# A change to a kernel

A Trainium2 kernel in raw Bass. Each change is traced through the code before it is run; then its result is given, and at the end why.

## The inputs

From the reference program:

~~~python
D_MODEL = 1024
BATCH = 1
SEQ = 512
DEPTH = 2
N_HEADS = 16
N_KV_HEADS = 4
HEAD_DIM = 64
GROUP = N_HEADS // N_KV_HEADS
ATTN_WIDTH = N_HEADS * HEAD_DIM
KV_WIDTH = N_KV_HEADS * HEAD_DIM
WINDOW = 128
BLOCK = 128
ATTN_IN = 2 * ATTN_WIDTH + 2 * KV_WIDTH
POOL_WIDTH = D_MODEL
POOL_WINDOWS = (2, 4, 8, 16)
N_POOL_GROUPS = len(POOL_WINDOWS)
POOL_GC = POOL_WIDTH // N_POOL_GROUPS
POOL_IN = 2 * POOL_WIDTH
N_MIXERS = 2
N_A = (DEPTH + 1) // 2
N_B = DEPTH // 2
EPS = 1e-6
CHUNK = 64
Q_BLOCK = 128
ROPE_THETA = 10000.0
SB_HEAD_DIM = 64
SB_WIDTH = D_MODEL // 2
SB_HEADS = SB_WIDTH // SB_HEAD_DIM
DF_HEAD_DIM = 64
DF_WIDTH = D_MODEL - SB_WIDTH
DF_HEADS = DF_WIDTH // (2 * DF_HEAD_DIM)
MIX_WIDTH = SB_WIDTH + DF_WIDTH
PROJ_WIDTH = 3 * SB_WIDTH + 3 * DF_WIDTH
D_FF = 4 * D_MODEL
_drawn_inputs = setup_inputs
def setup_inputs(seed=0):
    out = dict(first_inputs(seed))
    for name, value in second_inputs(seed + 1).items():
        if name != "x":
            out[name + "_2"] = value
    return out
def setup_inputs(seed=0):
    import zlib
    import numpy as np
    out = dict(_drawn_inputs(seed))
    spreads = {}
    factors = {'attn_sinks': 8.0,
     'attn_norm_2': 4.056,
     'subln_norm_2': 7.766,
     'lam_q2_2': 8.0,
     'mlp_norm_2': 3.682,
     'final_norm_2': 2.845}
    for name, (base, spread) in spreads.items():
        noise = np.random.default_rng([zlib.crc32(name.encode()), seed]).standard_normal(out[name].shape)
        drawn = base * np.exp(spread * noise) if base else spread * noise
        out[name] = __import__('jax').numpy.asarray(drawn.astype(out[name].dtype))
    for name, factor in factors.items():
        out[name] = (out[name] * factor).astype(out[name].dtype)
    return out
~~~

## The kernel

This version passes the check below. Parts that the changes do not touch are left out, as marked.

~~~python
import math
from contextlib import ExitStack
import concourse.bass as bass
from concourse import mybir
F32 = mybir.dt.float32
F32R = mybir.dt.float32r
BF16 = mybir.dt.bfloat16
ALU = mybir.AluOpType
ACT = mybir.ActivationFunctionType
P = 128
EPS = 1e-6
NEG = -1e30
# ... lines 13 to 16 left out
        before = self.n.get(name, 0)
        self.n[name] = before + k
        return before
def make_plan(depth):
    tally = Tally()
    def slot(kind, j, results, **more):
        return dict(kind=kind, j=j, t=tally.take("t"), r=tally.take("r", results), n=results, steps=[], **more)
    def use_in_place(step):
# ... lines 25 to 34 left out
        elif k in ("sb_pv", "sb_o", "df_sq"):
            step["o"] = step["of"]["o"]
        return step
    def use(**step):
        return use_in_place(step)
    plan = {}
    tally.take("r", 8)
    attn = [slot("k", j, 1) for j in range(2)] + [slot("v", j, 2) for j in range(2)]
    attn += [slot("q", j, 1) for j in range(8)] + [slot("z", j, 1) for j in range(8)]
    attn += [slot("out", j, 1) for j in range(8)]
# ... lines 45 to 51 stand in the diff
                attn[6 + i]["steps"].append(use(op=op, pair=pair))
    pool = [slot("pu", j, 1) for j in range(8)] + [slot("pz", j, 1) for j in range(8)]
    pool += [slot("mix", j, 4) for j in range(2)] + [slot("out", j, 1) for j in range(8)]
    plan["pool"] = pool
    for s in pool:
        s["operand"] = "M" if s["kind"] == "mix" else "X"
    pool[0]["steps"].append(use(op="stat"))
    for l in range(depth):
# ... lines 60 to 76 left out
        for d in range(4):
            first = 4 * (5 + 3 * d)
# ... lines 79 to 85 left out
        for p in range(4):
            first = 4 * (18 + 2 * p)
# ... lines 88 to 103 left out
def build(nc, x, norm_g, attn_w_in, attn_sinks, attn_w_out, pool_w_in, pool_w_mix, pool_scale,
          pool_w_out, final_g, w_in_2, w_o_2, attn_norm_2, subln_norm_2, lam_q1_2, lam_k1_2,
          lam_q2_2, lam_k2_2, mlp_norm_2, w_ff1_2, w_ff2_2, final_norm_2, rope_table, out):
    S, D = x.shape[1], x.shape[2]
    KT = D // P
    NB = S // P
    DEPTH = w_in_2.shape[0]
# ... lines 111 to 114 left out
    NS = S + NB
# ... lines 116 to 119 left out
    ORD = {3: 0, 2: 1, 0: 2, 1: 3}
    POOL_LOW = {0: range(18, 26), 1: range(18, 26)}
    G_NORM, G_FINAL, G_SCALE, G_ATTN, G_MLP, G_LAST, G_SUB = 0, 16, 24, 32, 48, 64, 72
    GROWS = G_SUB + DEPTH
    G_MID = GROWS
    with ExitStack() as ctx:
        def sb(name, shape, dt=F32, c=ctx):
            return c.enter_context(nc.sbuf_tensor(name, shape, dt))
        def sem(name):
            return ctx.enter_context(nc.semaphore(name))
        xT = sb("xT", [P, KT, S])
        XH, XL = sb("XH", [P, KT, S], F32R), sb("XL", [P, KT, S], F32R)
        MH, ML = sb("MH", [P, KT, S], F32R), sb("ML", [P, KT, S], F32R)
        operands = {"X": (XH, XL), "M": (MH, ML)}
        raw = sb("raw", [P, 2, KT * 256])
        WH, WL = sb("WH", [P, 4, KT * P], F32R), sb("WL", [P, 4, KT * P], F32R)
# ... lines 136 to 141 left out
        gain = sb("gain", [P, GROWS + KT])
        sink = sb("sink", [P, 16])
        lamw = sb("lamw", [P, 64])
        lamd = sb("lamd", [P, 2 * DEPTH])
        lame = sb("lame", [P, 2 * DEPTH])
        neglam = sb("neglam", [P, DEPTH])
        sq = sb("sq", [P, 2, S])
        acc = sb("acc", [P, S])
        rstd, res_rstd, nt = sb("rstd", [P, NS]), sb("res_rstd", [P, NS]), sb("nt", [P, NS])
        small = sb("small", [P, 64])
        tb = sb("tb", [P, 2, S])
        lamv = tb[:, 0, 0:4 * DEPTH * 64].rearrange("p (v n) -> p v n", v=4)
        U = ctx.enter_context(nc.psum_tensor("U", [P, 2, 512], F32))
        Z = ctx.enter_context(nc.psum_tensor("Z", [P, 2048], F32))
        T = ctx.enter_context(nc.psum_tensor("T", [P, 512], F32))
        O = ctx.enter_context(nc.psum_tensor("O", [P, 512], F32))
# ... lines 158 to 161 left out
        kd = sb("kd", [P, 4, S], c=a0)
        v0 = sb("v0", [P, NB, 256], c=a0)
# ... lines 164 to 182 left out
        xf = sb("xf", [P, KT, S], c=a3)
        yrow = sb("yrow", [P, NB, D], c=a3)
        a3.close()
        in_landed, gains_landed, par_landed = sem("in_landed"), sem("gains_landed"), sem("par_landed")
        raw_landed = [sem("raw_landed0"), sem("raw_landed1")]
        cs_landed = sem("cs_landed")
        hi_done, lo_done, lo_pool_done = sem("hi_done"), sem("lo_done"), sem("lo_pool_done")
        psum_done, result_taken = sem("psum_done"), sem("result_taken")
        const_f, const_ready = sem("const_f"), sem("const_ready")
        gain_done, gain_ready = sem("gain_done"), sem("gain_ready")
        lam_dot, lam_exp = sem("lam_dot"), sem("lam_exp")
# ... lines 194 to 199 stand in the diff
        p0_done, p0_free = sem("p0_done"), sem("p0_free")
        o_done, o_free = sem("o_done"), sem("o_free")
        negm_ready, exp_done, probs_ready = sem("negm_ready"), sem("exp_done"), sem("probs_ready")
        sigmoid_ready, zo_ready = sem("sigmoid_ready"), sem("zo_ready")
        product_ready, pair_ready = sem("product_ready"), sem("pair_ready")
        rope_shifted = sem("rope_shifted")
        df_weights_ready, sub_squares_ready = sem("df_weights_ready"), sem("sub_squares_ready")
        sub_ms_ready, sub_rsqrt_ready, df_out_ready = sem("sub_ms_ready"), sem("sub_rsqrt_ready"), sem("df_out_ready")
        sb_guarded, sb_summed = sem("sb_guarded"), sem("sb_summed")
        softplus_ready, sb_logs_ready, sb_weights_ready = sem("softplus_ready"), sem("sb_logs_ready"), sem("sb_weights_ready")
        relu_squared = sem("relu_squared")
        dve_step, act_step = sem("dve_step"), sem("act_step")
        y_done, y_dve, y_act = sem("y_done"), sem("y_dve"), sem("y_act")
        stored = sem("stored")
        freed, wo_tiles = {}, set()
        for name, part in plan.items():
# ... lines 216 to 220 left out
            elif name[0] == "ff":
                for i in range(16 * BLOCKS):
                    freed[part[0] + i] = part[1] + i + 1
        all_steps = [st for n, part in plan.items() if n in ("attn", "pool") or n[0] == "layer" for s in part for st in s["steps"]]
        all_stats = [st for st in all_steps if st["op"] == "stat"] + [p for n, p in plan.items() if "stat" in n or "stat" in n[0]]
        all_stats.sort(key=lambda st: st["zd"])
        NORMS = 3 + 2 * DEPTH
        MID = 2
        squares = [KT * (2 if s == MID else 1) for s in range(NORMS)]
        sums = [n - (s == NORMS - 1) for s, n in enumerate(squares)]
        swa_t_of = {st["pair"]: st for st in all_steps if st["op"] == "swa_t"}
        def raw_view(t):
            k = 4 if t in wo_tiles else 8
            n = 4 * 256 // k
            return raw[:, t // 2 % 2, :].rearrange("p (k n) -> p k n", k=k)[:, :, n * (t % 2):n * (t % 2) + n], k
# ... lines 236 to 242 stand in the diff
            w = P if n == 0 else 256
            c = P if n == 0 else 256 * (n % 2)
            if n < 2:
                return Z[:, 1024 * head + c:1024 * head + c + w]
            return Z[:, 1024 * head + 512 + c:1024 * head + 512 + c + w]
        def swa_part(head, n):
            return (896 * head, 896 * head + P) if n == 0 else (896 * head + 256 * n - P, 896 * head + 256 * n + P)
        def swa_round(i):
            return 512 * i, min(512 * i + 512, 2 * 896)
        pool_tiles = [plan["layer", l][at]["t"] + 2 for l in range(DEPTH) for at in POOL_LOW[l]]
        last_round, second_round = ({(l, st["p"]): st for l in range(DEPTH) for s in plan["layer", l] for st in s["steps"]
                                     if st["op"] == "sb_qk" and st["i"] == i} for i in (2, 1))
        def round_of(st):
            return 3 * st.get("d", st.get("p")) + st["i"]
# ... lines 257 to 273 left out
        def wait_low(engine, t):
            if t in pool_tiles:
                engine.wait_ge(lo_pool_done, pool_tiles.index(t) + 1)
            else:
                engine.wait_ge(lo_done, lo_count(t))
# ... lines 279 to 284 left out
        def pair_sources():
# ... lines 286 to 293 left out
            for l in range(DEPTH):
                w = w_in_2[l]
                dfq, sbq, third = 1536, 0, 512
                pairs = []
# ... lines 298 to 311 left out
        common = [(sink[:], attn_sinks[0].partition_broadcast(P))]
# ... lines 313 to 316 left out
        def _(sp):
            for half in range(2):
                c = slice(D // 2 * half, D // 2 * (half + 1))
                sp.dma_start(xin[:, :, c], x[0][:, c].rearrange("(s p) n -> p s n", p=P)).then_inc(in_landed, 16)
                if half == 0:
                    for dst, src in gains[4:]:
                        sp.dma_start(dst, src).then_inc(gains_landed, 16)
            pairs, layers = pair_sources()
            def load(p, src, phase, parity):
                if phase is not None:
                    if isinstance(phase, int):
                        wait_low(sp, phase)
                    else:
                        sp.wait_ge(lo_done, phase)
                k = src.shape[1]
# ... lines 332 to 340 stand in the diff
            for l in range(DEPTH):
                for src in layers[l]:
                    load(p, src, 2 * p - 3, p % 2)
                    p += 1
                with sp.Fori(0, BLOCKS) as b:
                    for i in range(8):
                        if i < 4:
                            src = w_ff1_2[l][:, bass.ds(b * D + 256 * i, 256)].rearrange("(k p) n -> p k n", p=P)
                        else:
                            c = 256 * (i - 4)
                            src = w_ff2_2[l][bass.ds(b * D, D), c:c + 256].rearrange("(k p) n -> p k n", p=P)
                        load(None, src, b * 16 + lo_count(2 * (p + i) - 3), (p + i) % 2)
                p += 8 * BLOCKS
            for m in range(2 * NB):
                n, c = m % NB, slice(512 * (m // NB), 512 * (m // NB) + 512)
                sp.wait_ge(y_act if m % 2 else y_dve, m // 2 + 1)
                sp.dma_start(out[0, n * P:(n + 1) * P, c], yrow[:, n, c]).then_inc(stored, 16)
            sp.wait_ge(stored, 16 * 2 * NB)
        @block.gpsimd
        def _(pool):
            g = nc.gpsimd
            def low_part(t):
                pool.wait_ge(raw_landed[t // 2 % 2], 16 * (t // 4 + 1))
                pool.wait_ge(hi_done, t + 1)
                pool.wait_ge(psum_done, freed[t - 4])
                src, shape = raw_view(t)
                g.tensor_tensor(w_slot(WL, t, shape), src, w_slot(WH, t, shape).bitcast(F32), ALU.subtract).then_inc(lo_pool_done, 1)
# ... lines 368 to 384 left out
            for s in range(NORMS):
                if s == 1:
                    for zs in [w for w in plan["attn"] if w["kind"] == "z"]:
                        pool.wait_ge(result_taken, zs["r"] + 1)
# ... lines 389 to 391 left out
                if s == 2:
                    for us in [w for w in plan["pool"] if w["kind"] == "pu"]:
                        j = us["j"]
                        pool.wait_ge(result_taken, us["r"] + 1)
                        if j >= 2:
                            pool.wait_ge(product_ready, 8 + j - 1)
                        g.tensor_tensor(pad[:, 2 + j % 2, PAD:], pad[:, j % 2, PAD:], pad[:, j % 2, PAD - 1:PAD + S - 1],
                                        ALU.add).then_inc(pair_ready, 1)
# ... lines 400 to 410 left out
                if s in (2, 4):
                    before = [w for w in plan["pool"] if w["kind"] == "out"][0]["r"] if s == 2 else plan["ff", 0][1]
                    pool.wait_ge(result_taken, before)
# ... lines 414 to 416 left out
                for i in range(sums[s]):
                    pool.wait_ge(sq_ready, n + 1)
                    dst = acc_mid if s == MID and i % 2 else acc
                    ahead = 2 if s == MID else 1
                    if i < ahead:
                        g.tensor_scalar(dst[:], sq[:, n % 2, :], EPS * D / P if dst is acc else 0.0, None, ALU.add).then_inc(acc_done, 1)
                    else:
                        pool.wait_ge(acc_done, n + 1 - ahead)
                        g.tensor_tensor(dst[:], dst[:], sq[:, n % 2, :], ALU.add).then_inc(acc_done, 1)
                    n += 1
        @block.scalar
        def _(act):
            a = nc.scalar
            loop_r = [0]
            count = dict(step=0, sq=0, negm=0)
            def after(ins):
                count["step"] += 1
                ins.then_inc(act_step, 1)
                act.wait_ge(act_step, count["step"])
            def conv(t, loop=None):
                if loop is None:
                    if t >= LAST_T:
                        return
                    act.wait_ge(raw_landed[t // 2 % 2], 16 * (t // 4 + 1))
                    if t >= 4:
                        act.wait_ge(psum_done, freed[t - 4])
                else:
                    act.wait_ge(raw_landed[t // 2 % 2], loop * 64 + 16 * (t // 4 + 1))
# ... lines 445 to 455 stand in the diff
                    if n >= 2:
                        act.wait_ge(acc_done, n - 1)
                    kw = dict(scale=gain[:, G_FINAL + kt:G_FINAL + kt + 1]) if i else {}
                    a.activation(sq[:, n % 2, :], xT[:, kt, :], ACT.Square, **kw).then_inc(sq_ready, 1)
                    count["sq"] += 1
            def stat(st, c0=0):
                act.wait_ge(z_done, st["zd"] + 1)
                c1 = NS if st.get("columns") else S
                y = (res_rstd if st.get("res") else rstd)[:, c0:c1]
                after(a.activation(y, Z[:, c0:c1], ACT.Ln))
                a.activation(y, y, ACT.Exp, scale=-0.5).then_inc(rsqrt_ready, 1)
            def mh(src, j, dst=None, **kw):
                a.activation((dst or MH)[:, j, :], src, ACT.Copy, **kw).then_inc(second_hi_ready, 1)
            def sigmoid(s):
                act.wait_ge(result_taken, s["r"] + 1)
# ... lines 471 to 473 left out
                a.activation(e, e, ACT.Exp, scale=-1.0).then_inc(sigmoid_ready, 1)
            def swa_exp(st):
                for i in range(2):
                    act.wait_ge(negm_ready, count["negm"] + 1)
# ... lines 478 to 483 left out
                    a.activation(small[:, 20 + b:24 + b], small[:, b:b + 4], ACT.Exp, bias=sink[:, h:h + 1]).then_inc(exp_done, 1)
            def swa_evict(st, i):
                c0, c1 = swa_round(i)
                act.wait_ge(p0_done, st["p0"] + i + 1)
                a.activation(pt0[:, c0:c1], T[:, 0:c1 - c0], ACT.Copy).then_inc(p0_free, 1)
            def swa_steps(s):
                by_op = {st["op"]: st for st in s["steps"]}
                if "swa_pv" in by_op:
                    st = by_op["swa_pv"]
                    act.wait_ge(o_done, st["o"] + 1)
                    a.activation(oraw[:, st["pair"], :], O[:], ACT.Copy).then_inc(o_free, 1)
# ... lines 495 to 500 left out
            def df_squares(st, l):
# ... lines 502 to 504 left out
                for n in range(NB):
                    i = a.activation(sq[:, 1, n * P:(n + 1) * P], O[:, n * P:(n + 1) * P], ACT.Square,
                                     scale=small[:, 24 + 2 * ORD[n]:25 + 2 * ORD[n]], accum_out=small[:, 40 + ORD[n]:41 + ORD[n]])
                i.then_inc(sub_squares_ready, 1)
            def df_rsqrt(st, l):
                act.wait_ge(sub_ms_ready, 4 * l + st["d"] + 1)
                after(a.activation(small[:, 52:56], small[:, 44:48], ACT.Ln))
                a.activation(small[:, 52:56], small[:, 52:56], ACT.Exp, scale=-0.5).then_inc(sub_rsqrt_ready, 1)
# ... lines 513 to 515 left out
            def df_exp(st):
                act.wait_ge(negm_ready, count["negm"] + 1)
# ... lines 518 to 538 left out
            def sb_evict(st):
                act.wait_ge(p0_done, st["p0"] + 1)
                if st["i"] < 4:
                    head, c0, cn = sb_t_part(st["i"])
                    a.activation(pt[:, head, c0:c0 + cn], T[:, 0:cn], ACT.Copy).then_inc(p0_free, 1)
                else:
                    a.activation(pt[:, :, 1024:1280], T[:].rearrange("p (h n) -> p h n", h=2), ACT.Copy).then_inc(p0_free, 1)
# ... lines 546 to 548 left out
            def shifted(s):
                if s["kind"] in ("dfk", "dfq"):
                    act.wait_ge(psum_done, s["r"] + 1)
                    act.wait_ge(result_taken, s["r"])
# ... lines 553 to 559 left out
            def layer_slot(s, l, before):
# ... lines 561 to 602 left out
                if qk:
                    conv(s["t"] + 2)
                for st in steps_of(s, "df_sq"):
                    df_squares(st, l)
                for st in steps_of(s, "df_sq"):
                    df_rsqrt(st, l)
                for st in qk[1:]:
                    df_exp(st)
# ... lines 611 to 628 stand in the diff
                swa_steps(s)
                if kind == "z":
                    if j:
                        act.wait_ge(product_ready, j)
                        mh(oraw[:, j - 1, :], j - 1)
                    sigmoid(s)
                    if j == 7:
                        act.wait_ge(product_ready, 8)
                        mh(oraw[:, 7, :], 7)
                if kind == "out":
                    prep(G_NORM + 8, j, s["r"])
            for s in plan["pool"]:
# ... lines 641 to 651 left out
                if kind == "mix":
# ... lines 653 to 655 left out
                    for i in range(4):
                        act.wait_ge(result_taken, s["r"] + i + 1)
# ... lines 658 to 660 left out
            for l in range(DEPTH):
# ... lines 662 to 669 left out
                def ff_block(b, first=False, last=False):
                    for i in range(16):
# ... lines 672 to 675 left out
                        if i < 8:
                            act.wait_ge(result_taken, b * 16 + (r0 + i + 1))
                            a.activation(sq[:, i % 2, :], tb[:, i % 2, :], ACT.Square).then_inc(relu_squared, 1)
                            a.activation(XH[:, i, :], tb[:, i % 2, :], ACT.Square).then_inc(second_hi_ready, 1)
# ... lines 680 to 687 left out
            for m in range(1, 2 * NB, 2):
                n, c = m % NB, 512 * (m // NB)
                act.wait_ge(y_done, m + 1)
                a.activation(yrow[:, n, c:c + 512], y_bank(m), ACT.Copy, scale=rstd[:, S + n:S + n + 1]).then_inc(y_act, 1)
        @block.vector
        def _(dve):
            v = nc.vector
            loop_r = [0]
            count = dict(step=0, xh=0, mh=0, stat=0, usq=0)
            def after(ins):
                count["step"] += 1
                ins.then_inc(dve_step, 1)
                dve.wait_ge(dve_step, count["step"])
            def conv(t, loop=None):
                if loop is None:
                    if t >= LAST_T:
                        return
                    dve.wait_ge(raw_landed[t // 2 % 2], 16 * (t // 4 + 1))
                    dve.wait_ge(hi_done, t + 1)
                    if t >= 4:
                        dve.wait_ge(psum_done, freed[t - 4])
                else:
                    dve.wait_ge(raw_landed[t // 2 % 2], loop * 64 + 16 * (t // 4 + 1))
                    dve.wait_ge(hi_done, loop * 16 + (t + 1))
                    dve.wait_ge(psum_done, loop * 16 + (loop_r[0] + t - 3))
                src, shape = raw_view(t)
                v.tensor_tensor(w_slot(WL, t, shape), src, w_slot(WH, t, shape).bitcast(F32), ALU.subtract).then_inc(lo_done, 1)
            def prep_lo(row, kt, to=(XH, XL)):
                count["xh"] += 1
                dve.wait_ge(normed_hi_ready, count["xh"])
                v.scalar_tensor_tensor(out=to[1][:, kt, :], in0=xT[:, kt, :], scalar=gain[:, row + kt:row + kt + 1],
                                       in1=to[0][:, kt, :].bitcast(F32), op0=ALU.mult, op1=ALU.subtract).then_inc(normed_ready, 1)
            def stat(st, c0=0):
                count["stat"] += 1
                dve.wait_ge(z_done, st["zd"] + 1)
                dve.wait_ge(rsqrt_ready, count["stat"])
                c1 = NS if st.get("columns") else S
                y, t = (res_rstd if st.get("res") else rstd)[:, c0:c1], nt[:, c0:c1]
                after(v.scalar_tensor_tensor(out=t, in0=y, scalar=-0.5, in1=y, op0=ALU.mult, op1=ALU.mult))
                v.tensor_tensor(t, t, Z[:, c0:c1], ALU.mult).then_inc(z_free, 1)
                dve.wait_ge(z_free, st["z"] + 1)
                i = v.scalar_tensor_tensor(out=y, in0=t, scalar=1.5, in1=y, op0=ALU.add, op1=ALU.mult)
                if c0 == 0 and not st.get("res"):
                    after(i)
                else:
                    i.then_inc(rstd_done, 1)
            def result(r, loop=None):
                if loop is None:
                    dve.wait_ge(psum_done, r + 1)
                    if r:
                        dve.wait_ge(result_taken, r)
                else:
                    dve.wait_ge(psum_done, loop * 16 + (r + 1))
                    dve.wait_ge(result_taken, loop * 16 + r)
                return U[:, r % 2, :]
# ... lines 743 to 873 left out
            def sb_low(st):
                count["mh"] += 1
                dve.wait_ge(second_hi_ready, count["mh"])
                v.tensor_tensor(XL[:, st["p"], :], O[:], XH[:, st["p"], :].bitcast(F32), ALU.subtract).then_inc(second_ready, 1)
                dve.wait_ge(second_ready, count["mh"])
                dve.sem_inc(o_free, 1)
# ... lines 880 to 940 left out
                    sb_low(st)
            df_mix = {l: {i + 1: st["d"] for i, x in enumerate(plan["layer", l]) for st in x["steps"] if st["op"] == "df_qk" and st["i"] == 2}
                      for l in range(DEPTH)}
            t_last = {(st["op"], l, st.get("d", st.get("p"))): st["p0"] for l in range(DEPTH) for x in plan["layer", l]
                      for st in x["steps"] if st["op"] in ("df_t", "sb_t")}
            weights_read = {(l, d): t_last["df_t", l, d - 2] if d > 1 else t_last["sb_t", l - 1, 3] if l else 0
                            for l in range(DEPTH) for d in range(4)}
            dve.wait_ge(gain_done, 1)
# ... lines 949 to 971 stand in the diff
                if last:
                    dve.wait_ge(result_taken, r + 1)
            def gated(i):
                dve.wait_ge(sigmoid_ready, i + 1)
                dve.wait_ge(zo_ready, i + 1)
                v.tensor_tensor(oraw[:, i, :], sq[:, i % 2, :], oraw[:, i, :], ALU.mult).then_inc(product_ready, 1)
            def silu_scale(i):
                dve.wait_ge(sigmoid_ready, 8 + i + 1)
                after(v.scalar_tensor_tensor(out=sz[:, i, :], in0=tb[:, i % 2, :], scalar=gain[:, G_SCALE + i:G_SCALE + i + 1],
                                             in1=sq[:, i % 2, :], op0=ALU.mult, op1=ALU.mult))
            for s in plan["attn"]:
# ... lines 983 to 988 left out
                if kind == "z" and not s["steps"]:
                    tiles_before()
                swa_steps(s)
                if kind == "z" and s["steps"]:
                    tiles_before()
                ps = result(r)
                rb = rstd[:, 0:S]
                if kind == "k":
                    for g in range(2):
# ... lines 998 to 1024 stand in the diff
                    v.tensor_tensor(tb[:, j % 2, :], ps, rb, ALU.mult).then_inc(result_taken, 1)
                    if j == 7:
                        low(oraw[:, 6, :], 6)
                        gated(7)
                        dve.wait_ge(product_ready, 8)
                        low(oraw[:, 7, :], 7)
                elif kind == "out":
                    add_x(ps, j, True, r)
                    prep_lo(G_NORM + 8, j)
            def pooled(j):
# ... lines 1035 to 1038 left out
                src, sh = 2 + j % 2, 2
                while sh < w:
                    dst = 5 if src == 4 else 4
                    after(v.tensor_tensor(pad[:, dst, PAD:], pad[:, src, PAD:], pad[:, src, PAD - sh:PAD + S - sh], ALU.add))
                    src, sh = dst, 2 * sh
# ... lines 1044 to 1047 left out
                v.scalar_tensor_tensor(out=pf[:, j % 2, :], in0=pad[:, src, PAD:], scalar=1.0 / w, in1=u,
                                       op0=ALU.mult, op1=ALU.subtract).then_inc(product_ready, 1)
            after(v.memset(pad[:, :, 0:PAD], 0.0))
            for s in plan["pool"]:
# ... lines 1052 to 1063 left out
                ps = result(r)
                rb = rstd[:, 0:S]
                if kind == "pu":
                    v.tensor_tensor(pad[:, j % 2, PAD:], ps, rb, ALU.mult).then_inc(result_taken, 1)
                elif kind == "pz":
                    v.tensor_tensor(tb[:, j % 2, :], ps, rb, ALU.mult).then_inc(result_taken, 1)
                elif kind == "mix":
                    for i in range(4):
                        if i:
                            ps = result(r + i)
                        c = 2 * i + j
                        dve.wait_ge(second_ready, count["mh"])
                        v.tensor_tensor(tb[:, i % 2, :], ps, sz[:, c, :], ALU.mult).then_inc(result_taken, 1)
# ... lines 1077 to 1082 left out
                    dve.wait_ge(result_taken, r + 4)
# ... lines 1084 to 1090 left out
            def take(s, i, l):
# ... lines 1092 to 1095 left out
                ps = result(r + i)
                rb = rstd[:, 0:S]
                if kind in ("dfk", "dfq"):
                    dve.wait_ge(rope_shifted, rope_of[l, kind, j])
                    scale = 0.125 if kind == "dfq" else 1.0
# ... lines 1101 to 1105 left out
                elif kind == "sbq":
                    v.scalar_tensor_tensor(out=qk[kind][:, j, :], in0=ps, scalar=0.125, in1=rb, op0=ALU.mult, op1=ALU.mult).then_inc(result_taken, 1)
                elif kind in ("dfv", "sbv"):
                    n = 2 * (j % 2) + i
                    c = 256 * (j // 2)
                    v.tensor_scalar(qk[kind][:, n, c:c + 256], ps[:, 0:256], rstd[:, S + n:S + n + 1], None, ALU.mult).then_inc(result_taken, 1)
                elif kind == "wo":
                    if l == 0 and j == 0 and i == 0:
                        dve.wait_ge(xt_ready, KT)
                    kt = 2 * (j % 4) + i
# ... lines 1116 to 1132 left out
            for l in range(DEPTH):
# ... lines 1134 to 1144 left out
                def ff_block(b, first=False, last=False):
                    for i in range(16):
# ... lines 1147 to 1150 left out
                        ps = result(r0 + i, b)
                        if i < 8:
                            v.scalar_tensor_tensor(out=tb[:, i % 2, :], in0=ps, scalar=0.0, in1=rstd[:, 0:S], op0=ALU.max,
                                                   op1=ALU.mult).then_inc(result_taken, 1)
                            dve.wait_ge(relu_squared, b * 8 + (u0 + i + 1))
                            dve.wait_ge(second_hi_ready, b * 8 + (m0 + i + 1))
                            v.tensor_tensor(XL[:, i, :], sq[:, i % 2, :], XH[:, i, :].bitcast(F32), ALU.subtract).then_inc(second_ready, 1)
                        else:
                            kt = i - 8
# ... lines 1160 to 1162 left out
                            elif last:
                                v.tensor_scalar(xf[:, kt, :], xT[:, kt, :], gain[:, G_LAST + kt:G_LAST + kt + 1], None, ALU.mult).then_inc(xt_ready, 1)
                ff_block(0, first=True)
# ... lines 1166 to 1168 left out
                count["mh"] += 8 * BLOCKS
                count["usq"] += 8 * BLOCKS
            stat(plan["last_stat"], S)
            dve.wait_ge(rstd_done, 2)
            for m in range(0, 2 * NB, 2):
                n, c = m % NB, 512 * (m // NB)
                dve.wait_ge(y_done, m + 1)
                v.tensor_scalar(yrow[:, n, c:c + 512], y_bank(m), rstd[:, S + n:S + n + 1], None, ALU.mult).then_inc(y_dve, 1)
        @block.tensor
        def _(pe):
# ... lines 1179 to 1187 stand in the diff
                else:
                    pe.wait_ge(result_taken, loop * 16 + (r - 1))
                return U[:, r % 2, :]
            def three(o, wh, wl, xh, xl, first, last, **kw):
                mm(o, wl, xh, start=first, stop=False, **kw)
                mm(o, wh, xl, start=False, stop=False, **kw)
                return mm(o, wh, xh, start=False, stop=last, **kw)
            def tile_parts(s, kts=None, ready=None):
# ... lines 1196 to 1202 stand in the diff
                    if kind == "wo":
                        res, k0 = r + i // 2, 2 * (i % 2)
                        o = begin(res) if i % 2 == 0 else U[:, res % 2, :]
                        base = 0 if s["second"] else 4
                        for k in range(k0, k0 + 2):
                            if ready and i < 2:
                                pe.wait_ge(second_ready, ready[k])
                            c = slice(256 * k + P * (i // 2), 256 * k + P * (i // 2) + P)
                            last = three(o, WH[:, t % 4, c], WL[:, t % 4, c], a[:, base + k, :], al[:, base + k, :], k == 0, k == 3)
                        if i % 2:
                            last.then_inc(psum_done, 1)
                    elif kind == "mix":
# ... lines 1215 to 1219 left out
                        last.then_inc(psum_done, 1)
                    elif kind[-1] == "v":
# ... lines 1222 to 1234 left out
                        if i % 2:
                            last.then_inc(psum_done, 1)
                    else:
                        o = begin(r) if i == 0 else U[:, r % 2, :]
                        order = kts or list(range(8))
                        for k in order[2 * i:2 * i + 2]:
                            if ready:
                                pe.wait_ge(ready["sem"], ready[k])
                            c = slice(P * k, P * k + P)
                            last = three(o, WH[:, t % 4, c], WL[:, t % 4, c], a[:, k, :], al[:, k, :], k == order[0], k == order[7])
                        if i == 3:
                            last.then_inc(psum_done, 1)
                return [lambda i=i: part(i) for i in range(4)]
            def stat(st):
                if not st.get("res"):
                    pe.wait_ge(acc_done, sum(squares[:stats[0] + 1]))
                    stats[0] += 1
                if st["z"]:
                    pe.wait_ge(z_free, st["z"])
                terms = [(eps_w, acc), (mean_w, acc_mid)] if st.get("mid") else [(mean_w, acc)]
                for i, (w, x) in enumerate(terms):
                    last = mm(Z[:, 0:S], w[:], x[:], start=i == 0, stop=i == len(terms) - 1)
                for n in range(NB if st.get("columns") else 0):
                    for i, (w, x) in enumerate(terms):
                        last = mm(Z[:, 512 + n:513 + n], x[:, P * n:P * n + P], w[:, 0:1], start=i == 0, stop=i == len(terms) - 1)
                last.then_inc(z_done, 1)
# ... lines 1261 to 1263 left out
            nc.tensor.transpose(Z[:, 0:GROWS], grow[:], ident[0:GROWS, 0:GROWS]).then_inc(gain_done, 1)
            for kt in range(KT):
                pe.wait_ge(in_landed, 16 * (1 + kt // (KT // 2)))
# ... lines 1267 to 1270 left out
                i.then_inc(psum_done, 1)
            pe.wait_ge(gain_ready, 1)
            def swa_qk(st):
                j, g = st["pair"], st["pair"] // 2
                q = [s for s in plan["attn"] if s["kind"] == "q" and s["j"] == j][0]
                pe.wait_ge(result_taken, q["r"] + 1)
                pe.wait_ge(z_free, st["z"])
                for n in range(NB):
                    k0 = max(n - 1, 0) * P
# ... lines 1280 to 1304 left out
            for s in plan["attn"]:
                kind = s["kind"]
                ready = None
                if s["t"] == 0:
                    ready = {"sem": normed_ready, **{k: k + 1 for k in range(8)}}
                if kind == "out" and s["j"] == 0:
                    ready = {"sem": second_ready, **{k: k + 1 for k in range(8)}}
                parts = tile_parts(s, ready=ready)
                by_op = {st["op"]: st for st in s["steps"]}
                if "swa_pv" in by_op:
                    swa_pv(by_op["swa_pv"])
                next_qk = [st for x in plan["attn"] if x["t"] == s["t"] + 1 for st in x["steps"] if st["op"] == "swa_qk"]
                for i in range(4):
                    if "swa_t" in by_op:
                        swa_t(by_op["swa_t"], i)
# ... lines 1320 to 1329 stand in the diff
                if kind == "pu" and s["j"] == 0:
                    ready = {"sem": normed_ready, **{k: 8 + k + 1 for k in range(8)}}
                if kind == "mix" and s["j"] == 0:
                    pe.wait_ge(second_ready, 16)
                if kind == "out" and s["j"] == 0:
                    kts = [0, 2, 4, 6, 1, 3, 5, 7]
                    ready = {"sem": second_ready, **{c: 16 + n + 1 for n, c in enumerate(kts)}}
                for part in tile_parts(s, kts=kts, ready=ready):
                    part()
                for st in s["steps"]:
                    stat(st)
            def pair_slot(l, kind, j):
                return [s for s in plan["layer", l] if s["kind"] == kind and s["j"] == j][0]
            def df_scores(st, l):
                d, i = st["d"], st["i"]
                pe.wait_ge(result_taken, pair_slot(l, "dfq", d)["r"] + 1)
# ... lines 1346 to 1352 left out
            def sb_scores(st, l):
                p, i = st["p"], st["i"]
                pe.wait_ge(result_taken, pair_slot(l, "sbq", p)["r"] + 1)
# ... lines 1356 to 1385 left out
            def df_pv(st, l):
# ... lines 1387 to 1389 left out
                pe.wait_ge(result_taken, pair_slot(l, "dfv", 1 + 2 * (d // 2))["r"] + 2)
# ... lines 1391 to 1396 left out
            def sb_pv(st, l):
# ... lines 1398 to 1400 left out
                pe.wait_ge(result_taken, pair_slot(l, "sbv", 1 + 2 * (p // 2))["r"] + 2)
# ... lines 1402 to 1420 left out
                        ready = {"sem": normed_ready, **{k: 16 + 16 * l + k + 1 for k in range(8)}}
# ... lines 1422 to 1495 left out
def kernel(**inputs):
# ... lines 1497 to 1501 left out
    for name in INPUTS:
        a = np.ascontiguousarray(inputs[name])
        arrays["in_" + name] = a
        args.append(nc.dram_tensor("in_" + name, a.shape, mybir.dt.from_np(a.dtype), kind="ExternalInput").ap())
# ... lines 1506 to 1511 left out
    args.append(nc.dram_tensor("in_rope_table", table.shape, mybir.dt.float32, kind="ExternalInput").ap())
    args.append(nc.dram_tensor("out_x", inputs["x"].shape, mybir.dt.float32, kind="ExternalOutput").ap())
    build(nc, *args)
    return run(nc, [arrays], core_ids=[0]).results[0]["out_x"]
~~~

## The check

Each version is built for the chip and then run in the instruction-level simulator with its race detector on. The run must end, and the outputs must be finite and agree with the reference within bounds. A version can fail by a data race, a semaphore race, a deadlock, NaN or inf, wrong values, a read of memory that it has not written, or a refusal by the build. The simulator fills memory that was never written with NaN and refuses most reads of bytes that still belong to an earlier tile.

## Change 1, to the kernel above

~~~diff
--- before.py
+++ after.py
@@ -45,7 +45,7 @@
     plan["attn"] = attn
     for s in attn:
         s["operand"] = "M" if s["kind"] == "out" else "X"
-    attn[0]["steps"].append(use(op="stat", columns=True))
+    attn[2]["steps"].append(use(op="stat", columns=True))
     for i in range(10):
         for op, pair in (("swa_pv", i - 2), ("swa_qk", i), ("swa_t", i - 1)):
             if 0 <= pair < 8:
@@ -194,6 +194,7 @@
         normed_hi_ready, normed_ready = sem("normed_hi_ready"), sem("normed_ready")
         second_hi_ready, second_ready = sem("second_hi_ready"), sem("second_ready")
         xt_ready = sem("xt_ready")
+        first_landed, first_hi_done, first_lo_done, xt_copied = (sem(n) for n in ("first_landed", "first_hi_done", "first_lo_done", "xt_copied"))
         sq_ready, acc_done = sem("sq_ready"), sem("acc_done")
         rsqrt_ready, rstd_done = sem("rsqrt_ready"), sem("rstd_done")
         z_done, z_free = sem("z_done"), sem("z_free")
@@ -236,7 +237,7 @@
         def w_slot(w, t, k):
             return w[:, t % 4, :].rearrange("p (k n) -> p k n", k=k)
         def x_bank(kt):
-            return [U[:, 0, :], U[:, 1, :], T[:], Z[:, 1536:2048], O[:], Z[:, 512:1024], Z[:, 1024:1536], U[:, 1, :]][kt]
+            return [U[:, 0, :], U[:, 1, :], T[:], Z[:, 1536:2048], O[:], Z[:, 512:1024], Z[:, 1024:1536], Z[:, 0:512]][kt]
         def y_bank(m):
             return [T[:], Z[:, 1536:2048], O[:], Z[:, 0:512], Z[:, 1024:1536], U[:, 0, :], U[:, 1, :], T[:]][m]
         def swa_scores(head, n):
@@ -332,9 +333,11 @@
                 dst = raw[:, parity, :].rearrange("p (k n) -> p k n", k=k)
                 sp.dma_start(dst, src).then_inc(raw_landed[parity], 16)
             p = 0
-            for src in pairs[:2]:
-                load(p, src, None, p % 2)
-                p += 1
+            half_rows = raw[:, 0, :].rearrange("p (k n) -> p k n", k=KT)
+            sp.dma_start(half_rows[:, 0:KT // 2, :], pairs[0][:, 0:KT // 2, :]).then_inc(first_landed, 16)
+            sp.dma_start(half_rows[:, KT // 2:, :], pairs[0][:, KT // 2:, :]).then_inc(raw_landed[0], 16)
+            load(1, pairs[1], None, 1)
+            p = 2
             for src in pairs[2:]:
                 load(p, src, 2 * p - 3, p % 2)
                 p += 1
@@ -445,11 +448,36 @@
                     act.wait_ge(psum_done, loop * 16 + (loop_r[0] + t - 3))
                 src, shape = raw_view(t)
                 a.activation(w_slot(WH, t, shape), src, ACT.Copy).then_inc(hi_done, 1)
-            def prep(row, kt, r, first=False, dst=XH, mid=False):
+            def first_half(k0):
+                src, shape = raw_view(0)
+                k = slice(k0, k0 + KT // 2)
+                if k0 == 0:
+                    act.wait_ge(first_landed, 16)
+                    a.activation(w_slot(WH, 0, shape)[:, k, :], src[:, k, :], ACT.Copy).then_inc(first_hi_done, 1)
+                else:
+                    act.wait_ge(raw_landed[0], 16)
+                    a.activation(w_slot(WH, 0, shape)[:, k, :], src[:, k, :], ACT.Copy).then_inc(hi_done, 1)
+            def first_hi(kt):
+                act.wait_ge(psum_done, kt + 1)
+                if kt == 0:
+                    act.wait_ge(gain_ready, 1)
+                a.activation(XH[:, kt, :], x_bank(kt), ACT.Copy, scale=gain[:, G_NORM + kt:G_NORM + kt + 1]).then_inc(normed_hi_ready, 1)
+            def first_copy(kt):
+                act.wait_ge(normed_ready, kt + 1)
+                a.activation(xT[:, kt, :], x_bank(kt), ACT.Copy).then_inc(xt_copied, 1)
+            def first_square(kt):
+                if kt < 4:
+                    act.wait_ge(result_taken, kt + 1)
+                else:
+                    act.wait_ge(xt_copied, kt - 3)
+                n = count["sq"]
+                if n >= 2:
+                    act.wait_ge(acc_done, n - 1)
+                a.activation(sq[:, n % 2, :], xT[:, kt, :], ACT.Square).then_inc(sq_ready, 1)
+                count["sq"] += 1
+            def prep(row, kt, r, dst=XH, mid=False):
                 act.wait_ge(result_taken, r + 1)
                 if row is not None:
-                    if first:
-                        act.wait_ge(gain_ready, 1)
                     a.activation(dst[:, kt, :], xT[:, kt, :], ACT.Copy, scale=gain[:, row + kt:row + kt + 1]).then_inc(normed_hi_ready, 1)
                 for i in range(2 if mid else 1):
                     n = count["sq"]
@@ -611,18 +639,26 @@
             act.preload_act_table_set("natural_log_exp_and_others")
             for dst, src in gains[:4]:
                 act.dma_start(dst, src).then_inc(gains_landed, 16)
+            for kt in range(KT):
+                first_hi(kt)
+                if kt == 4:
+                    first_half(0)
+            first_half(KT // 2)
+            conv(1)
             for dst, src in common:
                 act.dma_start(dst, src).then_inc(par_landed, 16)
-            for kt in range(KT):
-                prep(G_NORM, kt, kt, True)
-                if kt in (3, 6):
-                    conv(kt // 6)
-            act.wait_ge(lam_dot, 2 * DEPTH)
-            a.activation(lame[:], lamd[:], ACT.Exp).then_inc(lam_exp, 1)
+            for kt in range(4, KT):
+                first_copy(kt)
             for s in plan["attn"]:
                 t, j = s["t"], s["j"]
                 kind = s["kind"]
+                if t == 4:
+                    act.wait_ge(lam_dot, 2 * DEPTH)
+                    a.activation(lame[:], lamd[:], ACT.Exp).then_inc(lam_exp, 1)
                 conv(t + 2)
+                if t == 1:
+                    for kt in (4, 5, 6, 7, 0, 1, 2, 3):
+                        first_square(kt)
                 for st in s["steps"]:
                     if st["op"] == "stat":
                         stat(st)
@@ -949,23 +985,47 @@
             v.tensor_copy(gain[:, 0:GROWS], Z[:, 0:GROWS]).then_inc(gain_ready, 1)
             dve.wait_ge(gain_ready, 1)
             v.tensor_tensor(gain[:, G_MID:G_MID + KT], gain[:, G_FINAL:G_FINAL + KT], gain[:, G_ATTN:G_ATTN + KT], ALU.mult)
+            def first_lo(kt):
+                count["xh"] += 1
+                dve.wait_ge(normed_hi_ready, count["xh"])
+                v.scalar_tensor_tensor(out=XL[:, kt, :], in0=x_bank(kt), scalar=gain[:, G_NORM + kt:G_NORM + kt + 1],
+                                       in1=XH[:, kt, :].bitcast(F32), op0=ALU.mult, op1=ALU.subtract).then_inc(normed_ready, 1)
+            def first_copy(kt):
+                v.tensor_copy(xT[:, kt, :], x_bank(kt)).then_inc(result_taken, 1)
+            def first_half(k0):
+                src, shape = raw_view(0)
+                k = slice(k0, k0 + KT // 2)
+                lo, hi = w_slot(WL, 0, shape)[:, k, :], w_slot(WH, 0, shape)[:, k, :].bitcast(F32)
+                if k0 == 0:
+                    dve.wait_ge(first_landed, 16)
+                    dve.wait_ge(first_hi_done, 1)
+                    v.tensor_tensor(lo, src[:, k, :], hi, ALU.subtract).then_inc(first_lo_done, 1)
+                else:
+                    dve.wait_ge(raw_landed[0], 16)
+                    dve.wait_ge(hi_done, 1)
+                    v.tensor_tensor(lo, src[:, k, :], hi, ALU.subtract).then_inc(lo_done, 1)
             for kt in range(KT):
-                result(kt)
-                v.tensor_copy(xT[:, kt, :], x_bank(kt)).then_inc(result_taken, 1)
-                if kt:
-                    prep_lo(G_NORM, kt - 1)
-                if kt in (4, 7):
-                    conv(kt // 7)
-            dve.wait_ge(result_taken, KT)
-            prep_lo(G_NORM, KT - 1)
-            dve.wait_ge(par_landed, 16 * len(common))
-            for l in range(DEPTH):
-                for i in range(2):
-                    c = slice(64 * l, 64 * l + 64)
-                    v.tensor_tensor_reduce(lamw[:], lamv[:, 2 * i, c], lamv[:, 2 * i + 1, c], 1.0, 0.0, ALU.mult, ALU.add,
-                                           lamd[:, 2 * l + i:2 * l + i + 1]).then_inc(lam_dot, 1)
-                    dve.wait_ge(lam_dot, 2 * l + i + 1)
+                first_lo(kt)
+                if kt == 0:
+                    first_copy(0)
+                if kt == 3:
+                    first_half(0)
+                if kt == 6:
+                    first_half(KT // 2)
+            conv(1)
+            for kt in range(1, 4):
+                first_copy(kt)
+            dve.wait_ge(xt_copied, 4)
+            dve.sem_inc(result_taken, 4)
             dve.wait_ge(const_ready, 1)
+            def lambdas():
+                dve.wait_ge(par_landed, 16 * len(common))
+                for l in range(DEPTH):
+                    for i in range(2):
+                        c = slice(64 * l, 64 * l + 64)
+                        v.tensor_tensor_reduce(lamw[:], lamv[:, 2 * i, c], lamv[:, 2 * i + 1, c], 1.0, 0.0, ALU.mult, ALU.add,
+                                               lamd[:, 2 * l + i:2 * l + i + 1]).then_inc(lam_dot, 1)
+                        dve.wait_ge(lam_dot, 2 * l + i + 1)
             def add_x(ps, kt, last, r):
                 i = v.tensor_tensor(xT[:, kt, :], xT[:, kt, :], ps, ALU.add)
                 i.then_inc(result_taken, 1)
@@ -998,27 +1058,27 @@
                         src = slice(64 * g, 64 * g + 64)
                         for half in range(2):
                             dst = slice(64 * half, 64 * half + 64)
-                            if j:
-                                i = v.tensor_tensor(kd[dst, 2 * j + g, :], U[src, r % 2, :], rstd[dst, 0:S], ALU.mult)
-                            else:
-                                i = v.tensor_copy(kd[dst, 2 * j + g, :], U[src, r % 2, :])
+                            i = v.tensor_copy(kd[dst, 2 * j + g, :], U[src, r % 2, :])
                     i.then_inc(result_taken, 1)
+                elif kind == "v":
+                    for i in range(2):
+                        if j == 0 and i == 0:
+                            for st in s["steps"]:
+                                stat(st)
+                        if i or j:
+                            ps = result(r + i)
+                        n = 2 * j + i
+                        v.tensor_scalar(v0[:, n, :], ps[:, 0:256], rstd[:, S + n:S + n + 1], None, ALU.mult).then_inc(result_taken, 1)
                     if j == 0:
-                        for st in s["steps"]:
-                            stat(st)
-                        dve.wait_ge(result_taken, r + 1)
-                        for g in range(2):
+                        for g in range(4):
                             v.tensor_tensor(kd[:, g, :], kd[:, g, :], rb, ALU.mult)
+                        lambdas()
+                    else:
                         dve.wait_ge(lam_exp, 1)
                         for l in range(DEPTH):
                             lam_init = 0.8 - 0.6 * math.exp(-0.3 * l)
                             v.scalar_tensor_tensor(out=neglam[:, l:l + 1], in0=lame[:, 2 * l + 1:2 * l + 2], scalar=-lam_init,
                                                    in1=lame[:, 2 * l:2 * l + 1], op0=ALU.add, op1=ALU.subtract)
-                elif kind == "v":
-                    for i in range(2):
-                        ps = result(r + i)
-                        n = 2 * j + i
-                        v.tensor_scalar(v0[:, n, :], ps[:, 0:256], rstd[:, S + n:S + n + 1], None, ALU.mult).then_inc(result_taken, 1)
                 elif kind == "q":
                     v.scalar_tensor_tensor(out=q0[:, j % 4, :], in0=ps, scalar=0.125, in1=rb, op0=ALU.mult, op1=ALU.mult).then_inc(result_taken, 1)
                 elif kind == "z":
@@ -1179,9 +1239,10 @@
             mm = nc.tensor.matmul
             def begin(r, loop=None):
                 if r < KT + 2:
-                    need = {KT - 1: 2, KT: 1, KT + 1: KT}.get(r)
-                    if need:
-                        pe.wait_ge(result_taken, need)
+                    if r >= KT:
+                        pe.wait_ge(result_taken, r - KT + 1)
+                    elif r == KT - 1:
+                        pe.wait_ge(gain_ready, 1)
                 elif loop is None:
                     if r >= 2:
                         pe.wait_ge(result_taken, r - 1)
@@ -1196,7 +1257,9 @@
                 kind, t, r = s["kind"], s["t"], s["r"]
                 a, al = operands[s["operand"]]
                 def part(i):
-                    if i == 0 and kind[-1] != "v":
+                    if t == 0 and i == 0:
+                        pe.wait_ge(first_lo_done, 1)
+                    elif i == (2 if t == 0 else 0) and kind[-1] != "v":
                         wait_low(pe, t)
                     if i == 0 and kind[-1] == "v":
                         wait_low(pe, t - t % 2 + 1)
@@ -1320,10 +1383,10 @@
                     if i == 3:
                         for st in next_qk:
                             swa_qk(st)
+                    for st in s["steps"]:
+                        if st["op"] == "stat" and i == 2:
+                            stat(st)
                     parts[i]()
-                for st in s["steps"]:
-                    if st["op"] == "stat":
-                        stat(st)
             for s in plan["pool"]:
                 kind = s["kind"]
                 ready, kts = None, None
~~~

### Trace

1. Hunks in order.
   - The plan moves the first `stat` from `attn[0]` (k0, t=0) to `attn[2]` (v0, t=2).
   - Four semaphores are added: `first_landed`, `first_hi_done`, `first_lo_done`, `xt_copied`.
   - `x_bank(7)` becomes `Z[:, 0:512]`.
   - SP splits pair 0 into two DMAs.
   - ACT gains `first_half`, `first_hi`, `first_copy`, `first_square`. The parameter DMAs, squares and `lame` exp move.
   - DVE reads x straight from PSUM, copies tiles 0..3, leaves 4..7 to ACT and adds 4 by `sem_inc`. `lambdas` is delayed.
   - The k results stay unscaled and are scaled in v0.
   - PE changes `begin`, the weight wait for t=0, and the place of `stat`.

2. Numbering: `tally.take("r", 8)` gives the x transposes r 0..7. k0 is r=8, k1 r=9, v0 r=10,11, v1 r=12,13, q0 r=14. Tile numbers are 0,1,2,3,4. Moving the stat keeps it ahead of the SWA steps at `attn[6+i]`, so its z number stays the first.

3. Does x transpose 7 overwrite the gain transpose in Z bank 0? `begin(7)` waits `gain_ready` 1, incremented by the DVE copy out of `Z[:, 0:GROWS]`. That copy is done before the bank is rewritten. The other seven banks are distinct: U0, U1, T, Z3, O, Z1, Z2.

4. Do ACT and DVE meet in one x bank? `first_hi(kt)` waits `psum_done` kt+1. `first_lo(kt)` waits `normed_hi_ready` kt+1, after the ACT read. ACT `first_copy(kt)` waits `normed_ready` kt+1, after the DVE read. DVE copies of 0..3 follow the same bank's `first_lo`. No collision between these two.

5. Split DMA: `half_rows` has k=8, n=256. The first DMA fills k 0..3 and signals `first_landed`; the second fills k 4..7 and brings `raw_landed[0]` to 16. Each semaphore has one DMA in flight. Tile 1 also reads all eight rows of parity 0. ACT and DVE have each waited both semaphores before `conv(1)`, so those bytes are present. Load p=2 waits tile 1's low part, which follows both engines' reads.

6. Weights of t=0: parts 0 and 1 use k 0..3, and `first_lo_done` 1 covers WL and, through `first_hi_done`, WH. Part 2 takes `wait_low(pe, 0)`. `lo_done` becomes 1 at the second half and 2 at `conv(1)`, so the counts keep their meaning.

7. Is there a cycle in the prologue? DVE `first_half(0)` after kt=3 needs ACT `first_half(0)`, which follows `first_hi(4)` and needs only `psum_done` 5. PE holds no result wait before r=8. ACT `first_copy(4)` needs `normed_ready` 5, and DVE reaches `first_lo(7)` without needing ACT copies. The order makes progress.

8. Squares: ACT at t=1 takes 4,5,6,7,0,1,2,3. Pool adds eight tiles and PE `stat` waits `acc_done` 8 before part 2 of v0. At that point parts 0 and 1 have produced r=10 in U0. `begin(11)` needs `result_taken` 10, incremented by k1, which no longer needs rstd. DVE takes `result(10)`, then `stat`, whose `rsqrt_ready` comes from ACT at t=2. No cycle. Z banks 0 and 1 are free, since the squares follow ACT copies 5 and 7.

9. Scaling of kd: four groups are copied unscaled and multiplied by `rb` once in v0. `result(10)` and `result(11)` wait past both k increments, and `stat` waits its last rstd write with `after(i)`. Each of the four is scaled exactly once. `swa_qk` waits for q's result, which is later on DVE.

10. Lambdas: `lamv` lies in `tb[:, 0]`, whose first attention write is in the z slots. `lambdas()` waits `par_landed`. ACT waits `lam_dot` at t=4, DVE waits `lam_exp` in v1, after its own `lam_dot` increments at v0. ACT reaches t=4 without anything from DVE beyond v0. This closes.

11. Now `result_taken`. DVE issues, in order:
    - `first_lo(0)`, then `first_copy(0)` (+1), then `first_lo(1..7)`, `conv(1)`;
    - `first_copy(1)`, `(2)`, `(3)`, each +1 on completion;
    - `dve.wait_ge(xt_copied, 4)`, then `dve.sem_inc(result_taken, 4)`.
    
    Is the +4 ordered after copies 1..3? `xt_copied` 4 comes from ACT `first_copy(7)`, which waits `normed_ready` 8. That proves `first_lo(7)` complete, and with it `first_copy(0)`. It says nothing of the copies issued after it.

12. `sem_inc` is not attached to an engine instruction. The Trainium skill's PSUM page says that sequencer instructions wait only for earlier ones to be dispatched, and that an increment carried that way is no completion signal. So `result_taken` can go 1 → 5 while `first_copy(1)` is still queued or running. The printed `sb_low` treats its own `sem_inc(o_free, 1)` differently: it first waits `second_ready` for the preceding vector instruction. The old prologue had `dve.wait_ge(result_taken, KT)`; here nothing of that kind precedes the +4.

13. Who is exposed? PE `begin(9)` waits `result_taken` ≥ 2 and then writes U1 (k1), the bank that `first_copy(1)` reads. The value 2 can be copy 0 plus copy 1, or copy 0 plus the 4. ACT `first_square(1..3)` waits 2, 3, 4 and reads `xT[1..3]`; the same alternatives meet these waits. DVE `result(8)` waits 8, the sum of all, and is sound. `begin(8)` waits 1, met by copy 0 alone, since copy 0 is complete before ACT's last copy.

14. Does timing hide it? ACT has conv(1), the DMA issues and four 512-column PSUM copies. DVE has conv(1) and three such copies. The two finish close together, so neither order is forced. If copies finish first the values are right; only the ordering proof is missing.

15. Weighing: DMA split, bank 7, kd scaling and the moved stat and lambdas close. The one open place is the +4 on `result_taken`, which different increments can bring to 2, 3 or 4. The forecast is a semaphore race, with the data race on U1 and xT as its consequence. If the checker counts `sem_inc` as in order behind earlier vector instructions, the version would pass.

Verdict before the run: it fails with a semaphore race (chance of passing: 40 in 100).

### Result

The version failed with a semaphore race.

~~~text
SemaphoreRace: PE (I-6288) waits for semaphore $110 result_taken >= 2, which can be met by DVE (I-2787) (incremented it to 2) and also by DVE (I-2791) (incremented it to 8): on hardware the wait may pass after either.
~~~

## Trying a fix

Steps 11 to 13 found this: I-2787 is `first_copy(1)` bringing `result_taken` to 2, I-2791 the unattached `sem_inc` to 8, and I-6288 the wait in `begin(9)`. The repair is to order the +4 after copies 1 to 3, at its source, covering `first_square(1..3)` too.

~~~diff
--- before.py
+++ after.py
@@ -1016,4 +1016,5 @@
             for kt in range(1, 4):
                 first_copy(kt)
+            dve.wait_ge(result_taken, 4)
             dve.wait_ge(xt_copied, 4)
             dve.sem_inc(result_taken, 4)
~~~

The four DVE copies alone bring `result_taken` to 4, so the new wait can be met before the `sem_inc` and orders the +4 after all of them. Waits for 2, 3 and 4 then rest on copies only, and the total stays 8. No cycle arises, since no DVE copy waits for the +4. The remaining risk is a second fault behind this one, in the moved stat, the lambdas or left-out lines. Chance of passing: 84 in 100.

The patched version passed the check.

The patched version passed, though it was not run on a chip. The patch cures the fault: only the four copies can bring `result_taken` to 4, and the +4 follows that wait. The change stays whole. DVE now waits for its own copies before it goes on, an overlap that `result(8)` would in any case have ended by waiting for 8. The wait could equally stand between the `xt_copied` wait and the `sem_inc`.

## Why change 1 failed

A wait for at least a count is safe against an increment that it did not count when that increment is ordered after the wait, or after the increments that the wait counted. `xt_copied` gives neither for copies 1 to 3. The Trainium skill's PSUM page supplies the reason: a bare increment needs earlier instructions only dispatched. In the prologue before the change every +1 on `result_taken` was attached to its own copy, and each `result(kt)` waited for the earlier ones. A chip could be harmed on some schedules (not run): PE would overwrite `U[:, 1, :]` while its copy reads it, and ACT could square `xT` for tiles 1 to 3 before it is written.

The trace in hindsight. The forecast of a semaphore race was right, and steps 11 to 13 decided it and hold. Recounted, the DVE totals are 1, 2, 3, 4, 8.

Step 7's "needs only `psum_done` 5" is false: ACT's `first_half(0)` also waits for `first_landed` 16, and `first_hi(0)` before it waits for `gain_ready` 1. Neither comes after an x copy, so its finding of no cycle stands. Step 8 rests partly on the left-out v branch of `tile_parts`, and step 10 on left-out lines before the z slots. Step 14's "finish close together" is an estimate without figures. The result settles the doubt that closes step 15: the checker does not count this `sem_inc` as ordered behind earlier vector instructions. In the simulator, the pass of the patched version supports what steps 3 to 10 conclude. The trace named no second independent fault, and none showed.

To carry over. When a change adds a `sem_inc` to a semaphore that earlier instructions of the same engine increment on completion, check, for each wait that does not count it, that it is ordered after that wait or after the increments that the wait counts. A wait for their full count before the `sem_inc` is one way. A wait on another engine's semaphore covers only the instructions whose completion that chain proves.
